# A change to a kernel

A Trainium2 kernel in raw Bass. Each change is traced through the code before it is run; then its result is given, and at the end why.

## The inputs

From the reference program:

~~~python
D_MODEL = 1024
BATCH = 1
SEQ = 2048
DEPTH = 2
DEC_BATCH = 8
DEC_SEQ = 8
PAST_LEN = 16384
PAGE_SIZE = 128
N_PAIRS = DEPTH // 2
GLA_HEADS = 4
GLA_DK = D_MODEL // 16
GLA_DV = D_MODEL // 8
GLA_RANK = 16
GLA_TAU = 16.0
RET_HEADS = 4
RET_DK = D_MODEL // 16
RET_DV = D_MODEL // 8
AB_CHUNK = 64
ROPE_BASE = 10000.0
GDN_HEADS = 8
GDN_DK = D_MODEL // 8
GDN_DV = D_MODEL // 8
CONV_W = 4
CONV_CH = GDN_HEADS * (2 * GDN_DK + GDN_DV)
GDN_CHUNK = 64
EPS = 1e-6
kernel_name = "hybrid_gla_retnet_gdn_adaln_step"
F32 = jnp.float32
_drawn_inputs = setup_inputs
def setup_inputs(seed: int = 0) -> dict:
    key = jax.random.key(seed)
    ks = jax.random.split(key, 24)
    nrm = jax.random.normal
    n_ab = 2 * GLA_HEADS * GLA_DK + 2 * GLA_HEADS * GLA_DV + GLA_RANK + 2 * RET_HEADS * RET_DK + 2 * RET_HEADS * RET_DV
    w_ab = GLA_HEADS * GLA_DV + RET_HEADS * RET_DV
    n_c = CONV_CH + GDN_HEADS * GDN_DV + 2 * GDN_HEADS
    w_c = GDN_HEADS * GDN_DV
    dt = jnp.exp(jax.random.uniform(ks[20], (N_PAIRS, GDN_HEADS), minval=np.log(1e-3), maxval=np.log(1e-1)))
    return {
        "x_prompt": nrm(ks[0], (BATCH, SEQ, D_MODEL), F32),
        "x_sample": nrm(ks[1], (DEC_BATCH, DEC_SEQ, D_MODEL), F32),
        "state_gla": 0.1 * nrm(ks[2], (N_PAIRS, DEC_BATCH, GLA_HEADS, GLA_DK, GLA_DV), F32),
        "state_ret": 0.1 * nrm(ks[3], (N_PAIRS, DEC_BATCH, RET_HEADS, RET_DK, RET_DV), F32),
        "state_delta": 0.1 * nrm(ks[4], (N_PAIRS, DEC_BATCH, GDN_HEADS, GDN_DK, GDN_DV), F32),
        "state_conv": nrm(ks[5], (N_PAIRS, DEC_BATCH, CONV_W - 1, CONV_CH), F32),
        "c_prompt": nrm(ks[6], (BATCH, D_MODEL), F32),
        "c_sample": nrm(ks[7], (DEC_BATCH, D_MODEL), F32),
        "w_ada": nrm(ks[8], (DEPTH, D_MODEL, 3 * D_MODEL), F32) * D_MODEL ** -0.5,
        "b_ada": 0.02 * nrm(ks[9], (DEPTH, 3 * D_MODEL), F32),
        "g_pre": 1.0 + 0.02 * nrm(ks[10], (DEPTH, D_MODEL), F32),
        "g_post": 1.0 + 0.02 * nrm(ks[11], (DEPTH, D_MODEL), F32),
        "w_in_ab": nrm(ks[12], (N_PAIRS, D_MODEL, n_ab), F32) * D_MODEL ** -0.5,
        "w_gla_gate_up": nrm(ks[13], (N_PAIRS, GLA_RANK, GLA_HEADS * GLA_DK), F32) * GLA_RANK ** -0.5,
        "b_gla_gate": 0.1 * nrm(ks[14], (N_PAIRS, GLA_HEADS * GLA_DK), F32),
        "g_norm_gla": 1.0 + 0.02 * nrm(ks[15], (N_PAIRS, GLA_DV), F32),
        "g_norm_ret": 1.0 + 0.02 * nrm(ks[16], (N_PAIRS, RET_DV), F32),
        "w_out_ab": nrm(ks[17], (N_PAIRS, w_ab, D_MODEL), F32) * w_ab ** -0.5,
        "w_in_c": nrm(ks[18], (N_PAIRS, D_MODEL, n_c), F32) * D_MODEL ** -0.5,
        "conv_c": nrm(ks[19], (N_PAIRS, CONV_W, CONV_CH), F32) * CONV_W ** -0.5,
        "a_log_c": jnp.log(jax.random.uniform(ks[21], (N_PAIRS, GDN_HEADS), minval=1.0, maxval=16.0)),
        "dt_bias_c": dt + jnp.log(-jnp.expm1(-dt)),
        "g_norm_c": 1.0 + 0.02 * nrm(ks[22], (N_PAIRS, GDN_DV), F32),
        "w_out_c": nrm(ks[23], (N_PAIRS, w_c, D_MODEL), F32) * w_c ** -0.5,
    }
def setup_inputs(seed=0):
    import zlib
    import numpy as np
    out = dict(_drawn_inputs(seed))
    spreads = {}
    factors = {'g_post': 3.959, 'g_norm_gla': 5.89, 'g_norm_ret': 5.768, 'g_norm_c': 7.105}
    for name, (base, spread) in spreads.items():
        noise = np.random.default_rng([zlib.crc32(name.encode()), seed]).standard_normal(out[name].shape)
        drawn = base * np.exp(spread * noise) if base else spread * noise
        out[name] = __import__('jax').numpy.asarray(drawn.astype(out[name].dtype))
    for name, factor in factors.items():
        out[name] = (out[name] * factor).astype(out[name].dtype)
    return out
~~~

## The kernel

This version passes the check below. Parts that the changes do not touch are left out, as marked.

~~~python
from contextlib import ExitStack
import numpy as np
import concourse.bass as bass
from concourse import mybir
F32 = mybir.dt.float32
BF16, F16 = mybir.dt.bfloat16, mybir.dt.float16
ALU = mybir.AluOpType
ACT = mybir.ActivationFunctionType
P = 128
D = 1024
KT = D // P
BLK = 512
# ... lines 13 to 17 left out
H = 8
# ... lines 19 to 25 left out
HB = 64
C9 = 1 + NSEQ
LEVELS = (2, 4, 8, 16, 32)
# ... lines 29 to 101 left out
class Steps:
# ... lines 103 to 106 left out
    def link(self, ins, tick=None):
# ... lines 108 to 110 left out
        if tick:
            self.eng.sem_inc(tick, 1)
# ... lines 113 to 117 left out
def wait_apart(eng, sem, value, tick):
    wait(eng, sem, value)
    eng.sem_inc(tick, 1)
# ... lines 121 to 147 left out
class Cond:
    CH = 6
    def __init__(self, nc, ph, layer, io, modT, w, mod, gpre, gpost, gp, gs, cT, ident, sel, sel_s, psM, psT, psG):
        self.nc, self.layer, self.io, self.modT = nc, layer, io, modT
        self.w, self.mod, self.gpre, self.gpost, self.gp, self.gs, self.cT = w, mod, gpre, gpost, gp, gs, cT
# ... lines 153 to 157 left out
        self.small_in, self.mm, self.chain, self.mod_ready = s("c_small_in"), s("c_mm"), s("c_chain"), s("c_mod_ready")
# ... lines 159 to 164 left out
    def load(self, eng, n):
        if n >= self.ring:
            eng.wait_ge(self.mm, n - self.ring + 1)
        src = self.io["w_ada"][self.layer].rearrange("(k p) n -> p k n", p=P)[:, :, n * 512:(n + 1) * 512]
        eng.dma_start(self.w[n % self.ring], src).then_inc(self.w_in[n % self.ring], 16)
    def load_halves(self, eng, j):
        if 2 * j >= self.ring:
            eng.wait_ge(self.mm, 2 * j - self.ring + 2)
# ... lines 173 to 184 left out
    def pair(self, pe, j, ks=range(KT)):
# ... lines 186 to 188 left out
        before = [i for i in range(j) if self.psM[i] is self.psM[j]]
# ... lines 190 to 197 left out
        if KT - 1 in ks:
            last.then_inc(self.mm, 2)
    def add(self, dve, n):
        part = self.part(n)
        dve.wait_ge(self.mm, n + 1)
# ... lines 203 to 237 left out
    def gates(self, act, js=range(4)):
        for j in js:
            act.wait_ge(self.spread, j + 1)
            dst, rows = (self.gp, P) if j < 2 else (self.gs, NS)
            act.activation(dst[:, (j % 2) * 512:(j % 2 + 1) * 512], self.psG[j][0:rows, :], ACT.Copy).then_inc(self.gate_ready, 1)
    def store(self, sp):
# ... lines 244 to 246 left out
        sp.dma_start(self.io["gate_s"][self.layer], self.gs).then_inc(self.out, 16)
class Prep:
    def __init__(self, nc, ph, layer, x_prompt, x_sample, modT, ident, nt, pst, keep, room=None):
# ... lines 250 to 267 left out
        self.half_set, self.tick = s("half_set"), s("tick")
# ... lines 269 to 295 left out
    def rstd(self, pool, t, par, n):
        wait_apart(pool, self.sq, t + 1, self.tick)
# ... lines 298 to 319 left out
    def first_low(self, act, modT_ready, m_a, m_v, hi):
# ... lines 321 to 324 left out
        def scaled(k):
            act.activation(raw[:, k, :], raw[:, k, :], ACT.Identity,
                           bias=m[:, self.layer, k, 0:1], scale=m[:, self.layer, 8 + k, 0:1]).then_inc(m_a, 1)
# ... lines 328 to 366 left out
    def modulate_low(self, act, t):
# ... lines 368 to 370 left out
        for k in range(4):
            last = act.activation(self.hf[:, k, :], self.pst[0][:, k * P:(k + 1) * P], ACT.Identity,
                                  bias=m[:, self.layer, k, 0:1], scale=m[:, self.layer, 8 + k, 0:1])
# ... lines 374 to 549 left out
def product(nc, dst, lhs, rhs, before=lambda k: None):
# ... lines 551 to 555 left out
def phase_in_ab(nc, io, modT, seq):
# ... lines 557 to 584 left out
    RING, G = 4, 11 + 4 * TPB
    bank = ph.banks([f"b{i}" for i in range(RING)])
# ... lines 587 to 603 left out
    mm, evac = ph.sem("mm"), ph.sem("evac")
# ... lines 605 to 611 left out
    rows_out = RowWeights(ph, io["w_out_ab"], io["keep32"], [a[:].rearrange("p k n -> p (k n)") for a in weights.stage],
                          ((mm, G * (nb - 1)), (prep.lo_done, nt + 1)))
# ... lines 614 to 658 left out
    def _(sp):
# ... lines 660 to 762 left out
        sp.wait_ge(mm, G * nb)
# ... lines 764 to 776 left out
    def _(pool):
# ... lines 778 to 782 left out
        pool.wait_ge(cond.mm, 4)
# ... lines 784 to 815 left out
    def _(act):
# ... lines 817 to 842 left out
        def groups(b, n, next_square, first=False, rows_at={}):
            chain.turn(2 * b)
            for q, g in enumerate(order(n)):
                src = bank[q % RING]
                act.wait_ge(mm, b * G + q + 1)
# ... lines 848 to 865 left out
                if g == 6:
                    act.wait_ge(evac, RING + b * G + 7)
                    chain.link(act.activation(l[:, :, 0:n], y[:, :, 0:n], ACT.Abs))
                    chain.link(act.activation(l[:, :, 0:n], l[:, :, 0:n], ACT.Exp, scale=-1.0))
                    act.activation(l[:, :, 0:n], l[:, :, 0:n], ACT.Ln, bias=1.0).then_inc(gate_l, 1)
                if g == 9:
                    act.wait_ge(centred, b + 1)
                    wait(act, r_done, b)
                    act.activation(eq[:, :, 0:n], y[:, :, 0:n], ACT.Exp, scale=1.0 / TAU)
                    act.activation(ek[:, :, 0:n], y[:, :, 0:n], ACT.Exp, scale=-1.0 / TAU)
                    if n == BLK:
                        mid = l[:].rearrange("p g (t n) -> p g t n", n=P)[:, :, :, P // 2 - 1]
                        act.activation(dec[:, :, 0:2].rearrange("p t g -> p g t"), mid, ACT.Exp, scale=1.0 / TAU).then_inc(decays, 1)
                    else:
                        last = l[:, :, 0:n].rearrange("p g (s n) -> p g s n", n=LSEQ)[:, :, :, LSEQ - 1]
                        act.activation(dec_s[:, 0:2, :], last, ACT.Exp, scale=1.0 / TAU).then_inc(decays, 1)
# ... lines 882 to 1016 left out
    def _(pe):
# ... lines 1018 to 1039 left out
        def groups(b, n, next_tiles, first=False):
# ... lines 1041 to 1043 left out
            for q, g in enumerate(order(n)):
# ... lines 1045 to 1077 left out
                last.then_inc(mm, 1)
# ... lines 1079 to 1088 left out
class Finish:
    def __init__(self, nc, ph, banks, w_src, stage, dst_p, dst_s, w=None):
# ... lines 1091 to 1107 left out
        self.half_set, self.tick = s("half_set"), s("tick")
# ... lines 1109 to 1115 left out
    def project(self, pe, t, n, half, heads=range(H)):
        if 0 in heads:
            wait(pe, self.gated, t)
        for h in heads:
# ... lines 1120 to 1123 left out
        if H - 1 in heads:
# ... lines 1125 to 1129 left out
    def rstd(self, pool, t, n):
        pool.wait_ge(self.sq, 2 * t + 2)
        pool.tensor_tensor(self.ms[0:n, 0:1], self.ss[0:n, 0:1], self.ss[0:n, 1:2], ALU.add).then_inc(self.ms1, 1)
        wait_apart(pool, self.ms1, t + 1, self.tick)
# ... lines 1134 to 1147 left out
    def project_sample(self, pe, t, heads=range(H)):
        if 0 in heads:
            pe.wait_ge(self.gated, t)
        for h in heads:
# ... lines 1152 to 1156 left out
        if H - 1 in heads:
# ... lines 1158 to 1190 left out
class Early:
    def __init__(self, nc, ph, src, raw, x, xn, banks, mhalf, ident, modT, modT_ready, out, tmp):
# ... lines 1193 to 1197 left out
        self.x_in, self.sq, self.msd, self.rsd, self.xnd, self.tr, self.done, self.tick = (
            s(f"e_{n}") for n in ("x_in", "square", "mean", "rstd", "normed", "turned", "raw", "tick"))
# ... lines 1200 to 1212 left out
    def rstd(self, pool, t):
        wait_apart(pool, self.sq, t + 1, self.tick)
# ... lines 1215 to 1217 left out
    def norm(self, act, t):
        act.wait_ge(self.rsd, t + 1)
        act.activation(self.xn, self.x, ACT.Copy, scale=self.rs[:, t:t + 1]).then_inc(self.xnd, 1)
# ... lines 1221 to 1231 left out
    def scale_low(self, act):
        act.wait_ge(self.modT_ready, 1)
        act.wait_ge(self.done, TPB)
        for k in range(4):
            act.activation(self.raw[:, k, :], self.raw[:, k, :], ACT.Identity, bias=self.m[:, k, 0:1], scale=self.m[:, 8 + k, 0:1]
# ... lines 1237 to 1276 left out
def phase_mix_ab(nc, io, seq):
# ... lines 1278 to 1294 left out
    S = ph.sb("S", [P, PAIRS, DV])
# ... lines 1296 to 1316 left out
    fin = Finish(nc, ph, (y0, y1), None, None, io["x1"], io["x1_s"], io["rows_out"])
# ... lines 1318 to 1356 left out
    def _(sp):
# ... lines 1358 to 1394 left out
        sp.wait_ge(cond.mm, 6)
# ... lines 1396 to 1411 left out
    def _(pool):
# ... lines 1413 to 1418 left out
        def rstd(t, n):
            wait_apart(pool, var_ready, t + 1, fin.tick)
# ... lines 1421 to 1438 left out
    def _(act):
# ... lines 1440 to 1443 left out
        def oT_copy(t, n):
            act.wait_ge(o_turned, t + 1)
            wait(act, fin.yp, 2 * t)
            for i in range(2):
                last = act.activation(fin.oT_hi[:, 4 * i:4 * i + 4, 0:n], turned_o(i, n), ACT.Copy, scale=gn[:, i:i + 1])
# ... lines 1449 to 1496 left out
    def _(dve):
# ... lines 1498 to 1517 left out
        def stats(t, n, src):
            for h in range(H):
                last = dve.bn_stats(st[0:n, h, :], src(h))
            chain.link(last, tick=fin.tick)
# ... lines 1522 to 1613 left out
        dve.wait_ge(cond.mm, 6)
# ... lines 1615 to 1622 left out
    def _(pe):
# ... lines 1624 to 1630 left out
        def scores(t, par):
            wait_apart(pe, oT_ready, t - 1, fin.tick)
# ... lines 1633 to 1746 left out
class Pairs:
    ROWS = P // 4
    def __init__(self, nc, ph, x_prompt, x_sample, modT, ident, nt, pst, keep, hf_b, diff, rooms, h_s):
# ... lines 1750 to 1759 left out
        self.hf_a, self.hf_v, self.half_set, self.tick = s("hf_low"), s("hf_high"), s("half_set"), s("tick")
# ... lines 1761 to 1780 left out
    def rstd(self, pool, q):
        n, par = self.n(q), q % 2
        wait_apart(pool, self.sq, q + 1, self.tick)
# ... lines 1784 to 1802 left out
    def low(self, act, q):
        act.wait_ge(self.tr, q + 1)
        wait(act, self.hf_free, self.set_of(q))
        for k in range(4):
            last = act.activation(self.side(q)[:, k, :], self.pst[0][:, k * P:(k + 1) * P], ACT.Identity,
                                  bias=self.m[:, k, 0:1], scale=self.m[:, 8 + k, 0:1])
# ... lines 1809 to 1888 left out
def phase_in_c(nc, io, modT, seq):
# ... lines 1890 to 1959 left out
    G = len(ORDER)
    N = nb * G
# ... lines 1962 to 1993 left out
    def _(sp):
# ... lines 1995 to 2034 left out
        for n in range(N + 1):
# ... lines 2036 to 2038 left out
            if n < N:
# ... lines 2040 to 2048 left out
            if n < N:
# ... lines 2050 to 2089 left out
        for i in range(2):
            sp.wait_ge(acc_out[i], 32 * N // 2)
# ... lines 2092 to 2096 left out
    def _(pool):
# ... lines 2098 to 2123 left out
        for n in range(N + 1):
            b, p = divmod(n, G)
            if n < N and unit(n) is not None:
# ... lines 2127 to 2129 left out
            if n < N and unit(n) is not None:
# ... lines 2131 to 2133 left out
            if n < N:
# ... lines 2135 to 2141 left out
    def _(act):
# ... lines 2143 to 2161 left out
        def tap(n, side):
# ... lines 2163 to 2166 left out
            act.activation(acc[n % 2][:, side, :], ub[w % 2][side][:, CONV - 1:], ACT.Copy, scale=taps[:, g, CONV - 1:CONV]).then_inc(tapped[side], 1)
# ... lines 2168 to 2201 left out
        def strengths():
# ... lines 2203 to 2208 left out
            chain.link(act.activation(tmp[1], tmp[1], ACT.Exp, scale=-1.0))
# ... lines 2210 to 2226 left out
        for n in range(N + 1):
# ... lines 2228 to 2230 left out
            if n < N:
# ... lines 2232 to 2242 left out
            if n < N:
# ... lines 2244 to 2274 left out
    def _(dve):
# ... lines 2276 to 2350 left out
        for n in range(N + 1):
# ... lines 2352 to 2357 left out
            if n < N:
# ... lines 2359 to 2367 left out
            if n < N:
# ... lines 2369 to 2392 left out
    def _(pe):
# ... lines 2394 to 2507 left out
        for n in range(N):
# ... lines 2509 to 2521 left out
                token_columns(b)
            if b == LAST:
                if p == 3:
                    turn_halo()
                if p == 5:
                    cumulate()
                if p == 8:
                    turn_tails(0)
                if p == 10:
                    sample_gates()
                if p == 12:
                    turn_tails(1)
                if p == 15:
                    turn_tails(2)
        finish(N - 1)
    ph.end()
    io["keep"].close()
def phase_mix_c(nc, io, seq):
    ph = Phase(nc, "mixc")
    nt = seq // P
    names, tab = delta_tables(io)
    tv = table_views(tab, names)
    ident = io["first_tables"]["ident"]
    gn = ph.sb("gn", [P, 1])
    qkv = [first_chunks(io), ph.sb("qkv1", [P, NCH, P])]
    z = [ph.sb(f"z{i}", [P, H, DV]) for i in range(2)]
    col = [ph.sb(f"col{i}", [P, 40]) for i in range(2)]
    seg = [ph.sb(f"seg{i}", [P, H, P]) for i in range(2)]
    ebl = [ph.sb(f"ebl{i}", [P, H]) for i in range(2)]
    ktok = [ph.sb(f"ktok{i}", [P, H, P]) for i in range(2)]
    mat = {n: ph.sb(n, [P, H, P]) for n in ("vtok", "segw", "BT", "attn", "N", "X", "vn", "o1", "o", "S")}
    vtok, segw, BT, attn, N, X, vn, o1, o, S = mat.values()
    vd = X
    N0, T = ph.sb("N0", [P, H, HB]), ph.sb("T", [P, H, HB])
    Y64, sqk, sqq = N0, segw, attn
    lv = ph.sb("levels", [P, 2 * len(LEVELS), H, HB])
    BTm = {w: lv[:, 2 * i, :, :] for i, w in enumerate(reversed(LEVELS))}
    Y = {w: lv[:, 2 * i + 1, :, :] for i, w in enumerate(reversed(LEVELS))}
    ss = ph.sb("ss", [P, 2, H])
    sse = ph.sb("sse", [P, 2, H])
    rr = ph.sb("rr", [P, 2, H])
    rk2, ik = ph.sb("rk2", [P, H]), ph.sb("ik", [P, H])
    wk = [ph.sb(f"wk{i}", [P, H]) for i in range(2)]
    eps = ph.sb("eps", [P, H])
    sso = ph.sb("sso", [P, H])
    tq = [ph.sb(f"tq{i}", [P, H]) for i in range(4)]
    so = ph.sb("so", [P, H])
    A0, A1, B0, B1, C0, C1, y0, y1 = ph.banks(["A0", "A1", "B0", "B1", "C0", "C1", "y0", "y1"])
    view = lambda bank: bank[:].rearrange("p (h c) -> p h c", h=4)
    A, B, C, yv = ([view(x) for x in pair] for pair in ((A0, A1), (B0, B1), (C0, C1), (y0, y1)))
    half_view = lambda bank: bank[:].rearrange("p (h c) -> p h c", h=H)
    LY = [half_view(x)[:, 0:4] for x in (A0, C0)]
    LT = [half_view(x)[:, 0:4] for x in (B0, C1)]
    LN = [half_view(x)[:, 4:8] for x in (B0, C1)]
    L64Y, L64N = half_view(A0), half_view(A1)
    Ss = ph.sb("Ss", [P, H, NSEQ, DV])
    s = ph.sem
    gate_in, gn_in, oT_hi, init = s("gate_in"), s("gn_in"), s("oT_hi"), s("init")
    tile_in, rows_in, z_in = ([s(f"{n}{i}") for i in range(2)] for n in ("tile_in", "rows_in", "z_in"))
    k_turned, q_turned, v_turned, k_sq, q_sq = s("k_turned"), s("q_turned"), s("v_turned"), s("k_square"), s("q_square")
    ktok_ready, v_ready, k_eps, k_rs, k_rs2, wk_ready, ik_ready = (s(n) for n in (
        "ktok_ready", "v_ready", "k_eps", "k_rs", "k_rs2", "wk_ready", "ik_ready"))
    gram, qk_done, ebl_ready, lsub, lseg_ready, seg_ready, segw_ready, bt_ready, attn_ready = (s(n) for n in (
        "gram", "qk_done", "ebl_ready", "lsub", "lseg_ready", "seg_ready", "segw_ready", "bt_ready", "attn_ready"))
    n0_half, n0_ready, t0_ready, btm_ready, y_init = (s(n) for n in (
        "n0_half", "n0_ready", "t0_ready", "btm_ready", "y_init"))
    y_mm, y_ready, tn_mm, t_copied, n_copied, n_turned, n_low, n_high = (s(n) for n in (
        "y_mm", "y_ready", "tn_mm", "t_copied", "n_copied", "n_turned", "n_low", "n_high"))
    y64_mm, y64_ready, n64_mm, n64_ready = s("y64_mm"), s("y64_ready"), s("n64_mm"), s("n64_ready")
    r_mm, o1_mm, x_ready, o1_ready, v_mm, vn_ready, vd_ready, o2_mm, s_mm, o_ready, state_ready = (s(n) for n in (
        "r_mm", "o1_mm", "x_ready", "o1_ready", "v_mm", "vn_ready", "vd_ready", "o2_mm", "s_mm", "o_ready", "state_ready"))
    o_sq, so_ready, on_ready, o_turned, oT_ready, pool_chain = (s(n) for n in (
        "o_square", "so_ready", "on_ready", "o_turned", "oT_ready", "pool_chain"))
    s_in, s_out, rq_eps, rq_ready, kq_ready, rt_mm, ekl_ready, s_decayed, kseq_ready, room_clear, again_in = (s(n) for n in (
        "s_in", "s_out", "rq_eps", "rq_ready", "kq_ready", "rt_mm", "ekl_ready", "s_decayed", "kseq_ready", "room_clear", "again_in"))
    fin = Finish(nc, ph, (y0, y1), io["w_out_c"], [Ss[:, h] for h in range(H)], io["y_prompt"][0], io["y_sample"].rearrange("s l d -> (s l) d"))
    block = ph.block()
    NL = len(LEVELS)
    UNITS = D // P
    GRP, KEY_GRP = (0, 1), (1, 0)
    HALF = (slice(0, HB), slice(HB, P))
    BOTH, LOW = (0, 1), (0,)
    def gs(g):
        return slice(4 * g, 4 * g + 4)
    def heads(g):
        return [(i, 4 * g + i) for i in range(4)]
    def blocks(ap, w, odd):
        return ap.rearrange("p h (m e w) -> p h m e w", e=2, w=w)[:, :, :, odd, :]
    def nth(t, g, per=1, k=0):
        return 2 * per * t + 2 * k + g + 1
    ebl_s = ph.sb("ebl_s", [P, H, NSEQ])
    W = NSEQ * P
    lv_flat, qkv_flat = lv[:].rearrange("p l h c -> p (l h c)"), qkv[1][:].rearrange("p c n -> p (c n)")
    SLOTS = 5
    room = [(lv_flat, 0), (lv_flat, W), (lv_flat, 2 * W), (qkv_flat, 0), (qkv_flat, W)]
    kq = [a[:, at:at + W].rearrange("p (s c) -> p s c", s=NSEQ) for a, at in room]
    kq_diag = [a[:, at:at + NSEQ * (P + LSEQ)].rearrange("p (s r) -> p s r", s=NSEQ) for a, at in room]
    kseq = [a[0:NS].rearrange("n (s d) -> n s d", s=NSEQ) for a in (
        *(m[:].rearrange("p h c -> p (h c)") for m in (seg[1], segw, BT, o1, ktok[1], z[1])), qkv_flat[:, 2 * W:], qkv_flat[:, 0:W])]
    ekl = tq[0]
    eye2, eye_ready = N0[:, 0:2, :], s("eye_ready")
    R = (A[1], B[1])
    QK = (B[1], A[1])
    SHORT = LEVELS[:2]
    def turned(k, g):
        return True
    N_STEPS = [(k, g) for k in range(NL - 1) for g in range(2)]
    BY_DVE, BY_ACT = ([x for x in N_STEPS if turned(*x) == kind] for kind in (True, False))
    def n_count(t, k, g):
# ... lines 2631 to 2700 left out
    def _(pool):
        pool.memset(fin.mhalf[:], -0.5).then_inc(fin.half_set, 1)
        pool.memset(eps[:], EPS).then_inc(fin.half_set, 1)
        pool.memset(N[:], 0.0)
# ... lines 2705 to 2716 left out
        def key_scales(t, par, n):
# ... lines 2718 to 2727 left out
            for g in GRP:
                pool.wait_ge(seg_ready, nth(t, g))
                pool.tensor_tensor(segw[0:n, gs(g), 0:n], seg[par][0:n, gs(g), 0:n], bc(wk[par][0:n, gs(g)].unsqueeze(2), [n, 4, n]), ALU.mult
                                   ).then_inc(segw_ready, 1)
        def decayed_values(t, par):
            for g in GRP:
                pool.wait_ge(vn_ready, nth(t, g))
                pool.tensor_tensor(vd[:, gs(g), :], vn[:, gs(g), :], bc(seg[par][:, gs(g), P - 1:P], [P, 4, DV]), ALU.mult).then_inc(vd_ready, 1)
        def masked_levels(t, n, widths):
            pool.wait_ge(bt_ready, nth(t, 1))
            for w in widths:
                pool.tensor_tensor(BTm[w][0:n], BT[0:n, :, 0:HB], bc(tv[f"pick{w}"][0:n].unsqueeze(1), [n, H, HB]), ALU.mult
# ... lines 2740 to 2745 left out
        def out_norms(t, n, base):
            chain.turn(base)
            for g in GRP:
                c = gs(g)
                pool.wait_ge(o_sq, nth(t, g))
                wait_apart(pool, rq_ready, t + 1, fin.tick)
                chain.link(pool.tensor_tensor(tq[0][0:n, c], rr[0:n, 1, c], rr[0:n, 1, c], ALU.mult))
                chain.link(pool.tensor_tensor(tq[1][0:n, c], tq[0][0:n, c], sso[0:n, c], ALU.mult), tick=fin.tick)
                chain.link(pool.tensor_scalar(tq[2][0:n, c], tq[1][0:n, c], 1.0 / (DV * DV), EPS, ALU.mult, ALU.add))
                chain.link(pool.tensor_tensor(tq[3][0:n, c], tq[2][0:n, c], fin.mhalf[0:n, 0:4], ALU.pow))
                chain.link(pool.tensor_tensor(tq[3][0:n, c], tq[3][0:n, c], rr[0:n, 1, c], ALU.mult), tick=fin.tick)
                pool.tensor_scalar(so[0:n, c], tq[3][0:n, c], DV ** -0.5, None, ALU.mult).then_inc(so_ready, 1)
            chain.close(10)
        def sample_norms(base):
            chain.turn(base)
            pool.wait_ge(o_sq, nth(nt, 1))
            wait_apart(pool, rq_ready, nt + 1, fin.tick)
            chain.link(pool.tensor_tensor(tq[1][0:NS, :], rr[0:NS, 1, :], rr[0:NS, 1, :], ALU.mult))
            chain.link(pool.tensor_tensor(tq[1][0:NS, :], tq[1][0:NS, :], sso[0:NS, :], ALU.mult), tick=fin.tick)
            chain.link(pool.tensor_scalar(tq[2][0:NS, :], tq[1][0:NS, :], 1.0 / (DV * DV), EPS, ALU.mult, ALU.add))
            chain.link(pool.tensor_tensor(tq[3][0:NS, :], tq[2][0:NS, :], fin.mhalf[0:NS, :], ALU.pow))
            chain.link(pool.tensor_tensor(tq[3][0:NS, :], tq[3][0:NS, :], rr[0:NS, 1, :], ALU.mult), tick=fin.tick)
# ... lines 2768 to 2780 left out
        def body(t, par, base, next_half, x_half, n2=P):
# ... lines 2782 to 2790 left out
            if n2 != P:
                pool.wait_ge(tn_mm, nth(t, 1, NL, NL - 1))
# ... lines 2793 to 2820 left out
        residual(nt - 1, 1, nt // 2, P)
        fin.rstd_sample(pool, nt)
    @block.scalar
    def _(act):
        def weights_hi(units):
            for u in units:
                act.wait_ge(fin.weights.stage_in[u], 16)
                act.activation(fin.weights.w[0][:, :, u * P:(u + 1) * P], fin.weights.stage[u][:], ACT.Copy).then_inc(fin.weights.hi_done, 1)
        def last_decay(t, par, half, n):
            act.wait_ge(rows_in[par], 16 * (half + 1))
            if not isinstance(t, int) or t >= 2:
                act.wait_ge(state_ready, nth(t - 2, 1))
            if n == P:
                act.activation(ebl[par][:], seg[par][:, :, P - 1], ACT.Exp).then_inc(ebl_ready, 1)
            else:
                act.activation(ebl_s[:], seg[par][:, :, 0:n].rearrange("p h (s l) -> p h s l", l=LSEQ)[:, :, :, LSEQ - 1], ACT.Exp
                               ).then_inc(ebl_ready, 1)
        def decays(t, par, n, g):
            act.wait_ge(lseg_ready, t + 1)
            act.activation(seg[par][0:n, gs(g), 0:n], seg[par][0:n, gs(g), 0:n], ACT.Exp).then_inc(seg_ready, 1)
        def key_squares(t, par, n, g):
            act.wait_ge(k_turned, nth(t, KEY_GRP[g]))
            for i, h in heads(g):
                last = act.activation(sqk[0:n, h, :], B[g][0:n, i, :], ACT.Square, accum_out=ss[0:n, 0, h:h + 1])
            last.then_inc(k_sq, 1)
        def key_copy(t, par, n, g):
            act.activation(ktok[par][0:n, gs(g), :], B[g][0:n], ACT.Copy).then_inc(ktok_ready, 1)
        def query_squares(t, n):
            wait(act, rq_eps, t)
            for g in GRP:
                act.wait_ge(q_turned, nth(t, g))
                for i, h in heads(g):
                    last = act.activation(sqq[0:n, h, :], B[g][0:n, i, :], ACT.Square, accum_out=ss[0:n, 1, h:h + 1])
                last.then_inc(q_sq, 1)
        def evacuate(t, k, g, halves, widths):
            w = widths[k]
            last_width = k == len(widths) - 1
            act.wait_ge(tn_mm, nth(t, g, NL, k))
            if not last_width or w == LEVELS[-1]:
                rows = HALF[0] if last_width or halves == LOW else slice(0, P)
                act.activation(blocks(T[rows, gs(g), :], w, 0), blocks(LT[g][rows], w, 0), ACT.Copy).then_inc(t_copied, 1)
            if last_width:
                act.activation(N[HALF[0], gs(g), HALF[0]], LN[g][HALF[0]], ACT.Copy).then_inc(n_low, 1)
            elif not turned(k, g):
                act.activation(blocks(N0[rows, gs(g), :], w, 1), blocks(LN[g][rows], w, 1), ACT.Copy).then_inc(n_copied, 1)
        def levels(t, halves, widths, beside=lambda k: None):
            evacuate(t, 0, 0, halves, widths)
            beside(0)
            for k in range(1, len(widths)):
                evacuate(t, k - 1, 1, halves, widths)
                evacuate(t, k, 0, halves, widths)
# ... lines 2872 to 2879 stand in the diff
                for i, h in heads(g):
                    last = act.activation(o1[0:n, h, :], C[g][0:n, i, :], ACT.Copy, scale=col[par][0:n, 16 + h:17 + h])
                last.then_inc(o1_ready, 1)
        def new_values(t, n, par):
            act.wait_ge(wk_ready, t + 1)
            for g in GRP:
                act.wait_ge(v_mm, nth(t, g))
                for i, h in heads(g):
                    last = act.activation(vn[0:n, h, :], A[g][0:n, i, :], ACT.Copy, scale=wk[par][0:n, h:h + 1])
                last.then_inc(vn_ready, 1)
        def out_squares(t, n, junk=sqk):
            for g in GRP:
                act.wait_ge(o_ready, nth(t, g))
                for i, h in heads(g):
                    last = act.activation(junk[0:n, h, :], o[0:n, h, :], ACT.Square, accum_out=sso[0:n, h:h + 1])
                last.then_inc(o_sq, 1)
        def oT_copy(t, n):
            for g in GRP:
                act.wait_ge(o_turned, nth(t, g))
                act.activation(fin.oT_hi[:, gs(g), 0:n], yv[g][:, :, 0:n], ACT.Copy, scale=gn[:, 0:1]).then_inc(oT_hi, 1)
        def body(t, par, next_half, n2=P):
            early = t if isinstance(t, int) else 2
            nxt = 1 - par
            def beside(k):
                if k == 1 and early >= 2:
                    fin.square(act, t - 2, P, 1)
                if early == 0:
                    weights_hi([3 + k])
                if k >= 3:
                    decays(t + 1, nxt, n2, k - 3)
            last_decay(t + 1, nxt, next_half, n2)
            levels(t, BOTH, LEVELS, beside)
            key_squares(t + 1, nxt, n2, 1)
            across(t)
            key_copy(t + 1, nxt, n2, 1)
            key_squares(t + 1, nxt, n2, 0)
            key_copy(t + 1, nxt, n2, 0)
            if early >= 1:
                oT_copy(t - 1, P)
            first_outputs(t, P, par)
            new_values(t, P, par)
            out_squares(t, P)
            if early >= 1:
                fin.square(act, t - 1, P, 0)
            query_squares(t + 1, n2)
        for g in KEY_GRP:
            key_squares(0, 0, P, g)
            key_copy(0, 0, P, g)
        last_decay(0, 0, 0, P)
        for g in GRP:
            decays(0, 0, P, g)
# ... lines 2931 to 2940 left out
        def past_outputs(g):
            act.wait_ge(rt_mm, 4 * (g + 1))
            for i, h in heads(g):
                last = act.activation(vn[HB:HB + NS, h, :], R[g][HB:HB + NS, i, :], ACT.Copy, scale=col[0][HB:HB + NS, 16 + h:17 + h])
# ... lines 2945 to 2957 left out
    def _(dve):
# ... lines 2959 to 2968 left out
        def scaled_values(t, n):
            for g in GRP:
                dve.wait_ge(ik_ready, t + 1)
                dve.wait_ge(v_turned, nth(t, g))
                dve.tensor_tensor(vtok[0:n, gs(g), :], C[g][0:n], bc(ik[0:n, gs(g)].unsqueeze(2), [n, 4, P]), ALU.mult).then_inc(v_ready, 1)
        def key_products(t, par, n, halves):
            for g in GRP:
                dve.wait_ge(segw_ready, nth(t, g))
                dve.wait_ge(gram, nth(t, g))
                for e in halves:
                    rows, n_c = HALF[e], (n if e == 0 else HB)
                    last = dve.tensor_tensor(BT[rows, gs(g), 0:n_c], B[g][rows, :, e * HB:e * HB + n_c],
                                             segw[rows, gs(g), e * HB:e * HB + n_c], ALU.mult)
                last.then_inc(bt_ready, 1)
            for g in GRP:
                dve.wait_ge(bt_ready, nth(t, g))
                dve.tensor_tensor(N0[0:n, gs(g), :], BT[0:n, gs(g), 0:HB], bc(tv["pick1"][0:n].unsqueeze(1), [n, 4, HB]), ALU.mult
                                  ).then_inc(n0_half, 1)
            for g in GRP:
                dve.wait_ge(n0_half, nth(t, g))
                dve.tensor_tensor(N0[0:n, gs(g), :], N0[0:n, gs(g), :], bc(tv["eye_h"][0:n].unsqueeze(1), [n, 4, HB]), ALU.add
                                  ).then_inc(n0_ready, 1)
            for g in GRP:
                dve.wait_ge(n0_ready, nth(t, g))
                dve.transpose(T[0:n, gs(g), :].rearrange("p h c -> p (h c)"), N0[0:n, gs(g), :].rearrange("p h c -> p (h c)")
                              ).then_inc(t0_ready, 1)
        def attention(t, par, n, g, bank):
            dve.wait_ge(qk_done, nth(t, g))
            dve.tensor_tensor(attn[0:n, gs(g), 0:n], bank[0:n, :, 0:n], seg[par][0:n, gs(g), 0:n], ALU.mult).then_inc(attn_ready, 1)
        def y_part(t, k, g, halves, widths):
            w = widths[k]
            rows = HALF[0] if halves == LOW else slice(0, P)
            eye = blocks(tv["eye_h"][rows].unsqueeze(1), w, 0)
            dve.wait_ge(y_mm, nth(t, g, NL, k))
            dve.tensor_tensor(blocks(Y[w][rows, gs(g), :], w, 0), blocks(LY[g][rows], w, 0),
                              bc(eye, [HB if halves == LOW else P, 4, HB // (2 * w), w]), ALU.add).then_inc(y_ready, 1)
        def n_part(t, k, g, halves, widths):
            if k < len(widths) - 1 and turned(k, g):
                rows = HALF[0] if halves == LOW else slice(0, P)
                dve.wait_ge(t_copied, nth(t, g, NL, k))
                dve.transpose(N0[rows, gs(g), :].rearrange("p h c -> p (h c)"), T[rows, gs(g), :].rearrange("p h c -> p (h c)")
                              ).then_inc(n_turned, 1)
            elif k == len(widths) - 1 and 1 in halves:
                dve.wait_ge(tn_mm, nth(t, g, NL, k))
                dve.tensor_copy(N[HALF[1], gs(g), HALF[1]], LN[g][HALF[1]]).then_inc(n_high, 1)
        def levels(t, halves, widths, between, after):
            y_part(t, 0, 0, halves, widths)
            y_part(t, 0, 1, halves, widths)
            n_part(t, 0, 0, halves, widths)
            for k in range(1, len(widths)):
                y_part(t, k, 0, halves, widths)
                n_part(t, k - 1, 1, halves, widths)
                between(k)
                n_part(t, k, 0, halves, widths)
                y_part(t, k, 1, halves, widths)
# ... lines 3024 to 3031 stand in the diff
                    dve.wait_ge(r_mm, nth(t, g))
                else:
                    dve.wait_ge(rt_mm, 4 * (g + 1))
                dve.wait_ge(v_ready, nth(t, g))
                for i, h in heads(g):
                    last = dve.scalar_tensor_tensor(X[0:n, h, :], bank[g][0:n, i, :], col[par][0:n, 24 + h:25 + h], vtok[0:n, h, :],
                                                    ALU.mult, ALU.add)
                last.then_inc(x_ready, 1)
        def output(t, n, bank):
            for g in GRP:
                dve.wait_ge(o2_mm, nth(t, g))
                dve.wait_ge(o1_ready, nth(t, g))
                dve.tensor_tensor(o[0:n, gs(g), :], bank[g][0:n], o1[0:n, gs(g), :], ALU.add).then_inc(o_ready, 1)
        def state(t, par):
            for g in GRP:
                dve.wait_ge(s_mm, nth(t, g))
                for i, h in heads(g):
                    last = dve.scalar_tensor_tensor(S[:, h, :], S[:, h, :], ebl[par][:, h:h + 1], C[g][:, i, :], ALU.mult, ALU.add)
                last.then_inc(state_ready, 1)
        def gate(t, par, half, n):
            dve.wait_ge(z_in[par], 16 * (half + 1))
            for g in GRP:
                dve.wait_ge(so_ready, nth(t, g))
                for i, h in heads(g):
                    last = dve.scalar_tensor_tensor(o[0:n, h, :], o[0:n, h, :], so[0:n, h:h + 1], z[par][0:n, h, :], ALU.mult, ALU.mult)
                last.then_inc(on_ready, 1)
        def oT_rest(t, n):
            for g in GRP:
                dve.wait_ge(oT_hi, nth(t, g))
                dve.scalar_tensor_tensor(fin.oT_lo[:, gs(g), 0:n], yv[g][:, :, 0:n], gn[:, 0:1], fin.oT_hi[:, gs(g), 0:n],
                                         ALU.mult, ALU.subtract).then_inc(oT_ready, 1)
        def gated(t, n, i):
            if i == 0:
                dve.wait_ge(fin.rsd, t + 1)
                wait(dve, fin.done, t)
            c = slice(i * 512, (i + 1) * 512)
            last = dve.scalar_tensor_tensor(fin.y[0:n, c], fin.banks[i][0:n, :], fin.rs[0:n, 0:1], fin.gate[0:n, c], ALU.mult, ALU.mult)
            if i == 1:
                last.then_inc(fin.gated, 1)
        def body(t, par, z_half, n2=P):
            early = t if isinstance(t, int) else 2
            nxt = 1 - par
            def between(k):
                if k >= 3:
                    attention(t, par, P, k - 3, QK[k - 3])
            def after(k):
                if k >= 3 and early >= 2:
                    gated(t - 2, P, k - 3)
            levels(t, BOTH, LEVELS, between, after)
            if early >= 1:
                gate(t - 1, nxt, z_half, P)
# ... lines 3083 to 3093 left out
            if n2 != P:
                dve.tensor_copy(attn[HALF[1], :, 0:NS], bc(tv["eye_h"][HALF[1]].unsqueeze(1), [HB, H, NS]))
                for g in GRP:
# ... lines 3097 to 3143 left out
        dve.wait_ge(tn_mm, nth(nt, 1, NL, 1))
# ... lines 3145 to 3153 left out
        for g in GRP:
            dve.wait_ge(vn_ready, nth(nt, g))
            for i, h in heads(g):
                last = dve.tensor_scalar(vd[0:NS, h, :], vn[0:NS, h, :], ekl[0:NS, h:h + 1], None, ALU.mult)
            last.then_inc(vd_ready, 1)
        for g in GRP:
            dve.wait_ge(o2_mm, nth(nt, g))
            dve.tensor_copy(o[0:NS, gs(g), :], B[g][0:NS]).then_inc(o_ready, 1)
# ... lines 3162 to 3174 left out
    def _(pe):
        mm, turn = nc.tensor.matmul, nc.tensor.transpose
        def project(t, n, part):
            fin.project(pe, t, n, part // 2, range(4 * (part % 2), 4 * (part % 2) + 4))
        def turn_k(t, par, half, n, g):
            pe.wait_ge(tile_in[par], 32 * (half + 1) if not isinstance(t, int) or t else 16)
            if t and g == 1:
                pe.wait_ge(attn_ready, nth(t - 1, 0))
            elif t:
                pe.wait_ge(t_copied, nth(t - 1, 0, NL, NL - 1))
                inverse_ready(t - 1, 0)
            for i, h in heads(g):
                last = turn(B[g][0:n, i, :], qkv[par][:, 8 + h, 0:n], ident)
            last.then_inc(k_turned, 1)
        def grams(t, par, n):
            for g in GRP:
                pe.wait_ge(ktok_ready, nth(t, KEY_GRP[g]))
                for i, h in heads(g):
                    last = mm(B[g][0:n, i, 0:n], qkv[par][:, 8 + h, 0:n], qkv[par][:, 8 + h, 0:n], start=True, stop=True)
                last.then_inc(gram, 1)
        def turn_v(t, par, n):
            for g in GRP:
                wait(pe, o1_ready, nth(t - 1, g) if not isinstance(t, int) or t else 0)
                for i, h in heads(g):
                    last = turn(C[g][0:n, i, :], qkv[par][:, 16 + h, 0:n], ident)
                last.then_inc(v_turned, 1)
        def turn_q(t, par, n):
            for g in GRP:
                pe.wait_ge(bt_ready, nth(t, g))
                for i, h in heads(g):
                    last = turn(B[g][0:n, i, :], qkv[par][:, h, 0:n], ident)
                last.then_inc(q_turned, 1)
        def query_keys(t, par, n, g, bank, part=(0, 1)):
            if 0 in part:
                pe.wait_ge(q_sq, nth(t, 1))
            for i, h in heads(g):
                if i // 2 in part:
                    last = mm(bank[0:n, i, 0:n], qkv[par][:, 8 + h, 0:n], qkv[par][:, h, 0:n], start=True, stop=True)
            if 1 in part:
                last.then_inc(qk_done, 1)
        def turn_o(t, n):
            wait(pe, fin.gated, t)
            for g in GRP:
                pe.wait_ge(on_ready, nth(t, g))
                for i, h in heads(g):
                    last = turn(yv[g][:, i, 0:n], o[0:n, h, :], ident[0:n, 0:n])
                last.then_inc(o_turned, 1)
        def inverse_ready(t, g):
            pe.wait_ge(n_low, nth(t, g))
            pe.wait_ge(n_high, nth(t, g))
        def y_product(t, k, g, halves, widths):
            w = widths[k]
            pe.wait_ge(btm_ready, NL * t + k + 1)
            if k == 0:
                wait_apart(pe, t0_ready, nth(t, g), fin.tick)
            else:
                wait_apart(pe, t_copied, nth(t, g, NL, k - 1), fin.tick)
            for i, h in heads(g):
                for e in halves:
                    rows = HALF[e]
                    last = mm(LY[g][rows, i, :], BTm[w][rows, h, :], T[rows, h, :], start=True, stop=True)
            last.then_inc(y_mm, 1)
        def tn_products(t, k, g, halves, widths):
            w = widths[k]
            last_width = k == len(widths) - 1
            if k == 0:
                pe.wait_ge(n0_ready, nth(t, g))
            else:
                pe.wait_ge(n_turned if turned(k - 1, g) else n_copied, n_count(t, k - 1, g))
            wait_apart(pe, y_ready, nth(t, g, NL, k), fin.tick)
            for i, h in heads(g):
                for e in halves:
                    rows = HALF[e]
                    if not last_width or (w == LEVELS[-1] and e == 0):
                        last = mm(LT[g][rows, i, :], N0[rows, h, :], Y[w][rows, h, :], start=True, stop=True)
                    if last_width or not turned(k, g):
                        last = mm(LN[g][rows, i, :], Y[w][rows, h, :], N0[rows, h, :], start=True, stop=True)
            last.then_inc(tn_mm, 1)
        def levels(t, halves, widths, beside):
            if t:
                pe.wait_ge(o_ready, nth(t - 1, 1))
                pe.wait_ge(state_ready, nth(t - 1, 1))
            pe.wait_ge(v_ready, nth(t, 1))
            y_product(t, 0, 0, halves, widths)
            y_product(t, 0, 1, halves, widths)
            beside(0, 0)
            pe.wait_ge(q_sq, nth(t, 0))
            tn_products(t, 0, 0, halves, widths)
            beside(0, 1)
            for k in range(1, len(widths)):
                y_product(t, k, 0, halves, widths)
                tn_products(t, k - 1, 1, halves, widths)
                beside(k, 0)
                tn_products(t, k, 0, halves, widths)
# ... lines 3269 to 3285 stand in the diff
            for g in GRP:
                for i, h in heads(g):
                    last = mm(C[g][:, i, :], qkv[par][:, h, :], S[:, h, :], start=True, stop=True)
                last.then_inc(o1_mm, 1)
# ... lines 3290 to 3296 stand in the diff
        def values(t, n):
            for g in GRP:
                pe.wait_ge(x_ready, nth(t, g))
                for i, h in heads(g):
                    last = mm(A[g][0:n, i, :], N[0:n, h, 0:n], X[0:n, h, :], start=True, stop=True)
                last.then_inc(v_mm, 1)
        def attend(t, n, bank):
            for g in GRP:
                pe.wait_ge(vn_ready, nth(t, g))
                for i, h in heads(g):
                    last = mm(bank[g][0:n, i, :], attn[0:n, h, 0:n], vn[0:n, h, :], start=True, stop=True)
                last.then_inc(o2_mm, 1)
        def states(t, par):
            for g in GRP:
                pe.wait_ge(v_ready, nth(t + 1, g))
                pe.wait_ge(vd_ready, nth(t, g))
                for i, h in heads(g):
                    last = mm(C[g][:, i, :], ktok[par][:, h, :], vd[:, h, :], start=True, stop=True)
                last.then_inc(s_mm, 1)
        def body(t):
            par, nxt = t % 2, 1 - t % 2
            half, n2 = (t + 1) // 2, P if t + 1 < nt else NS
            def beside(k, part):
                if k < 2 and t >= 2:
                    fin.project(pe, t - 2, P, 1, [4 + 2 * k + part])
                if k in (2, 3):
                    query_keys(t, par, P, k - 2, QK[k - 2], (part,))
                if k == 4 and part == 1:
# ... lines 3325 to 3335 stand in the diff
            if t >= 1:
                wait(pe, fin.weights.lo_done, UNITS)
                pe.wait_ge(oT_ready, nth(t - 1, 1))
                fin.project(pe, t - 1, P, 0, range(0, 4))
            turn_v(t + 1, nxt, n2)
            attend(t, P, A)
            if t >= 1:
                fin.project(pe, t - 1, P, 0, range(4, 8))
            states(t, par)
            turn_q(t + 1, nxt, n2)
            if t >= 1:
                fin.project(pe, t - 1, P, 1, range(0, 4))
            if t == nt - 1:
                for g in GRP:
                    query_keys(t + 1, nxt, n2, g, B[g])
                fin.project(pe, t - 1, P, 1, range(4, 6))
        for g in KEY_GRP:
            turn_k(0, 0, 0, P, g)
        turn_v(0, 0, P)
        grams(0, 0, P)
        turn_q(0, 0, P)
        pe.wait_ge(init, 1)
        pe.wait_ge(y_init, 1)
        for t in range(nt):
            body(t)
        def past(h):
            pe.wait_ge(kq_ready, h + 1)
            for q_ in range(NSEQ):
                last = mm(R[h // 4][:, h % 4, :], kq[h % SLOTS][:, q_, :], Ss[:, h, q_, :], start=q_ == 0, stop=q_ == NSEQ - 1)
            last.then_inc(rt_mm, 1)
        def sample_attend():
            for g in GRP:
                pe.wait_ge(vn_ready, nth(nt, g))
                pe.wait_ge(o1_ready, nth(nt, g))
                for i, h in heads(g):
                    last = mm(B[g][0:NS, i, :], attn[:, h, 0:NS], vn[:, h, :], start=True, stop=True)
                last.then_inc(o2_mm, 1)
        def sample_state(h):
            pe.wait_ge(kseq_ready, h + 1)
            pe.wait_ge(vd_ready, nth(nt, h // 4))
            if h >= 2:
                pe.wait_ge(state_ready, 2 * nt + h - 1)
            for q_ in range(NSEQ):
                last = mm((A, C)[h % 2][q_ // 4][:, q_ % 4, :], kseq[h][:, q_, :], vd[0:NS, h, :], start=True, stop=True)
            last.then_inc(s_mm, 1)
        pe.wait_ge(o_ready, nth(nt - 1, 1))
        pe.wait_ge(state_ready, nth(nt - 1, 1))
        pe.wait_ge(v_ready, nth(nt, 1))
        pe.wait_ge(s_in, 16 * H)
        y_product(nt, 0, 0, LOW, SHORT)
        y_product(nt, 0, 1, LOW, SHORT)
        fin.project(pe, nt - 2, P, 1, [6, 7])
        past(0)
        pe.wait_ge(attn_ready, nth(nt, 1))
# ... lines 3390 to 3465 left out
~~~

## The check

Each version is built for the chip and then run in the instruction-level simulator with its race detector on. The run must end, and the outputs must be finite and agree with the reference within bounds. A version can fail by a data race, a semaphore race, a deadlock, NaN or inf, wrong values, a read of memory that it has not written, or a refusal by the build. The simulator fills memory that was never written with NaN and refuses most reads of bytes that still belong to an earlier tile. The race detector takes semaphore waits and drains, with what follows from them, as order. Queue order serves between TensorE's matmuls and transposes, except in the row-tile case below; on another engine it does not order a compute instruction's write after an earlier compute instruction's read, whatever the distance. It also counts as data races, when nothing orders them, two engines on one PSUM bank and 32-partition quadrant, reads included; two matmuls from different row tiles of one tiling mode into one bank and quadrant; and two Pool instructions in which different Q7 cores both read or both write the same 16 partitions, the cores being counted from each operand's start partition. A wait on an engine's compute instruction covers its earlier compute instructions. Most reads of SBUF or PSUM bytes last written under another tensor's name are refused, padding included.

## Change 1, to the kernel above

~~~diff
--- before.py
+++ after.py
@@ -2872,8 +2872,9 @@
                 beside(k)
             evacuate(t, len(widths) - 1, 1, halves, widths)
         def across(t):
-            act.wait_ge(y64_mm, t + 1)
-            act.activation(Y64[HALF[1]], L64Y[HALF[1]], ACT.Copy, scale=-1.0).then_inc(y64_ready, 1)
+            for g in GRP:
+                act.wait_ge(y64_mm, nth(t, g))
+                act.activation(Y64[HALF[1], gs(g), :], L64Y[HALF[1], gs(g), :], ACT.Copy, scale=-1.0).then_inc(y64_ready, 1)
         def first_outputs(t, n, par):
             for g in GRP:
                 act.wait_ge(o1_mm, nth(t, g))
@@ -3024,8 +3025,9 @@
                 after(k)
             n_part(t, len(widths) - 1, 1, halves, widths)
         def across(t):
-            dve.wait_ge(n64_mm, t + 1)
-            dve.tensor_copy(N[HALF[0], :, HALF[1]], L64N[HALF[0]]).then_inc(n64_ready, 1)
+            for g in GRP:
+                dve.wait_ge(n64_mm, nth(t, g))
+                dve.tensor_copy(N[HALF[0], gs(g), HALF[1]], L64N[HALF[0], gs(g), :]).then_inc(n64_ready, 1)
         def corrected(t, par, n, bank):
             for g in GRP:
                 if n == P:
@@ -3269,17 +3271,28 @@
                 y_product(t, k, 1, halves, widths)
                 beside(k, 1)
             tn_products(t, len(widths) - 1, 1, halves, widths)
-        def across_y(t):
+        def y64(h):
+            return mm(L64Y[HALF[1], h, :], BT[HALF[0], h, HALF[1]], T[HALF[0], h, :], start=True, stop=True)
+        def n64(h):
+            return mm(L64N[HALF[0], h, :], Y64[HALF[1], h, :], N[HALF[1], h, HALF[1]], start=True, stop=True)
+        def across_first(t):
+            wait_apart(pe, t_copied, nth(t, 0, NL, NL - 1), fin.tick)
+            for i, h in heads(0):
+                last = y64(h)
+            last.then_inc(y64_mm, 1)
+        def across_both(t):
             wait_apart(pe, t_copied, nth(t, 1, NL, NL - 1), fin.tick)
-            for h in range(H):
-                last = mm(L64Y[HALF[1], h, :], BT[HALF[0], h, HALF[1]], T[HALF[0], h, :], start=True, stop=True)
-            last.then_inc(y64_mm, 1)
-        def across_n(t):
-            for g in GRP:
-                inverse_ready(t, g)
-            wait_apart(pe, y64_ready, t + 1, fin.tick)
-            for h in range(H):
-                last = mm(L64N[HALF[0], h, :], Y64[HALF[1], h, :], N[HALF[1], h, HALF[1]], start=True, stop=True)
+            inverse_ready(t, 0)
+            wait_apart(pe, y64_ready, nth(t, 0), fin.tick)
+            for i in range(4):
+                y_last, n_last = y64(4 + i), n64(i)
+            y_last.then_inc(y64_mm, 1)
+            n_last.then_inc(n64_mm, 1)
+        def across_last(t):
+            inverse_ready(t, 1)
+            wait_apart(pe, y64_ready, nth(t, 1), fin.tick)
+            for i, h in heads(1):
+                last = n64(h)
             last.then_inc(n64_mm, 1)
         def state_outputs(t, par):
             inverse_ready(t, 1)
@@ -3290,7 +3303,7 @@
         def state_keys(t, par):
             for g in GRP:
                 if g == 1:
-                    pe.wait_ge(n64_ready, t + 1)
+                    pe.wait_ge(n64_ready, nth(t, 1))
                 for i, h in heads(g):
                     last = mm(A[g][:, i, :], qkv[par][:, 8 + h, :], S[:, h, :], start=True, stop=True)
                 last.then_inc(r_mm, 1)
@@ -3325,11 +3338,12 @@
                     turn_k(t + 1, nxt, half, n2, 1)
             levels(t, BOTH, LEVELS, beside)
             turn_k(t + 1, nxt, half, n2, 0)
-            across_y(t)
+            across_first(t)
             state_outputs(t, par)
+            across_both(t)
             if t >= 1:
                 turn_o(t - 1, P)
-            across_n(t)
+            across_last(t)
             state_keys(t, par)
             grams(t + 1, nxt, n2)
             values(t, P)
~~~

### Trace

1. The hunks, in order.
- ScalarE `across`: one copy of `L64Y[HALF[1]]` (bank A0) into `Y64` (= `N0`) becomes two, per `gs(g)`; waits `y64_mm`, increments `y64_ready`, both now twice per tile.
- VectorE `across`: one copy of `L64N[HALF[0]]` (bank A1) into `N` becomes two; waits `n64_mm`, increments `n64_ready`.
- TensorE: `across_y` and `across_n` become `across_first`, `across_both`, `across_last`; banks A0, A1; semaphores `t_copied`, `n_low`, `n_high`, `y64_ready`, `y64_mm`, `n64_mm`, `fin.tick`.
- `state_keys`: the `n64_ready` wait becomes `nth(t, 1)`.
- TensorE `body`: order is `across_first`, `state_outputs`, `across_both`, `turn_o`, `across_last`, `state_keys`.

2. Semaphore counts. `nth(t, g) = 2t + g + 1`: t=0 gives 1, 2; t=7 gives 15, 16; `nt = 2048 // 128 = 16`, so t=15 gives 31, 32. TensorE increments `y64_mm` once in `across_first` and once in `across_both`, reaching 2t+1 and 2t+2. `n64_mm` rises once in `across_both` and once in `across_last`. `y64_ready` and `n64_ready` rise twice per tile. The `t_copied` waits at t=0 are `nth(0, 0, 5, 4) = 9` and `nth(0, 1, 5, 4) = 10`, and `evacuate` increments `t_copied` on all ten steps because `w == LEVELS[-1]` on the last. Every printed wait matches its producer. Any further use of these semaphores in the sample part is left out.

3. Deadlock? ScalarE order: `levels`, `key_squares(t+1, 1)`, `across`, `key_copy`, and later `first_outputs`, which waits on `o1_mm`. `across` g=1 waits for `y64_mm >= 2t+2`, from `across_both`. That function needs `t_copied` 10t+10 and `n_low` (both from ScalarE `levels`, earlier), `n_high` (VectorE `levels`) and `y64_ready >= 2t+1` (ScalarE `across` g=0, which needs only `across_first`). `state_outputs` in front of it shows `inverse_ready(t, 1)`; the rest of its head is not printed. `turn_o(t-1)` waits on `on_ready` from VectorE `gate`, which follows `levels`; the place of VectorE `across` in its `body` is left out. No cycle appears in the printed lines.

4. Bank geometry. `half_view` cuts a 512-column fp32 bank into 8 heads of 64 columns. Heads 0-3 are columns 0-255, heads 4-7 are columns 256-511 of the same bank. `L64Y[HALF[1]]` is A0, partitions 64-127 (quadrants 2, 3). `L64N[HALF[0]]` is A1, partitions 0-63 (quadrants 0, 1). The Trainium skill, PSUM — Partial Sum Buffer, states that a different address in the same bank and quadrant still collides, so both head groups count as one resource.

5. Bank A0, TensorE against ScalarE across. ScalarE g=0 reads A0 after `act.wait_ge(y64_mm, nth(t, g))`. TensorE next writes A0 in `y64(4 + i)`. Can the two overlap? `wait_apart(pe, y64_ready, nth(t, 0), fin.tick)` stands before the loop, and `y64_ready` is attached to the copy itself. Closed by that wait. ScalarE g=1 reads after `y_last`; the next A0 write is `A[0]` in `state_keys`, behind `wait_apart(pe, y64_ready, nth(t, 1), fin.tick)` in `across_last`. Ordered as well.

6. Bank A0, `across_first` against earlier readers. `LY[0]` is A0 heads 0:4, read by VectorE `y_part(t, 4, 0)`. `tn_products(t, 4, 0)` waits for that `y_ready` value earlier in the TensorE stream. Group 1 uses `LY[1]` in C0, not A0. The earlier `t_copied` wait (9 instead of 10) suffices for the operands: `y64(h)` for h 0-3 reads `T[HALF[0], h]`, written by `evacuate(t, 4, 0)`, increment 10t+9. `BT` is covered by `btm_ready` following `bt_ready`.

7. Row tiles in `across_both`. `y64` takes operands from partitions 0-63, `n64` from partitions 64-127: different row tiles, now interleaved. Do they share a bank? `y64` writes A0 and `n64` writes A1, so no. `state_outputs` writes C0 and C1 with 128 rows, other banks again.

8. `Y64` aliases `N0`. ScalarE g=0 writes `N0[64:128, 0:4]`; its last reader is `tn_products(t, 4, 0)`, earlier on TensorE than the matmul carrying `y64_mm`, and matmuls complete in program order. ScalarE g=1 writes `N0[64:128, 4:8]` after `tn_products(t, 4, 1)` by the same chain, while `n64(0..3)` reads only heads 0-3 of SBUF. Disjoint bytes.

9. Bank A1, earlier reader. `QK[1] = A[1]` is read by VectorE `attention(t, g=1)` in `between(4)`. `n64(0..3)` moved earlier. `inverse_ready(t, 0)` waits on `n_high` from `n_part(t, 4, 0)`, which VectorE issues after `between(4)`; a wait on a compute instruction covers the engine's earlier compute instructions. Closed.

10. Bank A1, VectorE `across` g=0 against `across_last`. At t=0: `n_last.then_inc(n64_mm, 1)` sets `n64_mm` to 1. VectorE passes `dve.wait_ge(n64_mm, nth(t, g))` and reads `L64N[HALF[0], gs(0), :]`: A1, quadrants 0-1, columns 0-255, then raises `n64_ready` to 1. TensorE goes on to `across_last` (no `turn_o` at t=0) and writes `n64(4..7)`: A1, quadrants 0-1, columns 256-511. What orders those writes after the VectorE read?
- `inverse_ready(t, 1)`: `n_low` comes from ScalarE `levels`, `n_high` from `n_part(t, 4, 1)`, the end of VectorE `levels`. VectorE `across` depends on `across_both`, which follows `state_outputs` and its own `inverse_ready(t, 1)`, so `n_high` necessarily precedes the copy.
- `y64_ready >= 2`: ScalarE copy g=1, which waits only on `y64_mm`. No knowledge of the VectorE copy passes through it.
- For t >= 1, `turn_o` waits on `fin.gated` and `on_ready`; `gate` is printed straight after `levels`, and `gated(t-2)` runs inside it. At t=0 `turn_o` is skipped altogether.
- The only printed wait on `n64_ready` is in `state_keys`, after `across_last`.

In the other direction, the VectorE copy waits only for `n64_mm >= 1`, not for the `across_last` matmuls. Neither access is ordered before the other. TensorE writes and VectorE reads the same bank and quadrants, which the check counts as a race even on disjoint columns. The old code had all eight `n64` matmuls ahead of one copy, so this pair is new.

11. `state_keys`. g=0 writes A0, covered in step 5. g=1 writes A1 after `n64_ready >= 2t+2`, which covers both VectorE copies and the `N` writes that `values` reads later. `fin.tick` gains extra increments; no printed line waits on it.

12. Operands. Sliced shapes are [64, 4, 64] on both sides of each copy, fp32, ScalarE and VectorE reading PSUM with one PSUM input. No new allocation or semaphore, nothing for the build to refuse.

13. Weighing. Counts, bank A0, the row tiles and the aliasing of `N0` close on printed lines, and no deadlock shows. Step 10 remains: the VectorE copy of `L64N[HALF[0], gs(0), :]` and the matmuls `n64(4..7)` share bank A1, quadrants 0-1, with no wait between them, already at tile 0 and on any schedule. The forecast is a data race, a PSUM bank conflict on A1.

Verdict before the run: it fails with a data race (chance of passing: 5 in 100).

### Result

The version failed with a data race.

~~~text
PsumBankConflict: PSUM bank conflict (core 0): PE WRITE(mixc_A1) and the earlier DVE READ(mixc_A1) both use PSUM bank 1, partitions 0-31, and nothing orders them: the earlier instruction is DVE instruction #2070 and engine PE is only synchronized with DVE instructions through #2067.
Prior Instruction I-21674 : DVE TensorCopy wait:S[mixc_n64_mm]>=1 out=[dt.float32@mixc_N_set+64:[[1024, 64], [128, 4], [1, 64]]] in=[dt.float32@mixc_A1_set:[[512, 64], [1, 256]]]  update:S[mixc_n64_ready]++1
Current Instruction I-22916 :  PE Matmult out=[dt.float32@mixc_A1_set+256:[[512, 64], [1, 64]]] in=[dt.float32@mixc_N_set+66112:[[1024, 64], [1, 64]], dt.float32@mixc_N0_set+33024:[[512, 64], [1, 64]]] start_tensor_calc=True stop_tensor_calc=True tile_size=(64, 64) tile_position=(64, 0) 
~~~

## Trying a fix

Step 10 found it: the read with `mixc_n64_mm`>=1 is VectorE's group-0 copy at tile 0, and the matmul at `mixc_A1_set+256` is `n64(4)` in `across_last`. TensorE must wait for `n64_ready` at `nth(t, 0)` before that loop, keeping both halves split.

~~~diff
--- before.py
+++ after.py
@@ -3291,4 +3291,5 @@
         def across_last(t):
             inverse_ready(t, 1)
+            pe.wait_ge(n64_ready, nth(t, 0))
             wait_apart(pe, y64_ready, nth(t, 1), fin.tick)
             for i, h in heads(1):
~~~

`n64_ready` reaches 2t+1 with the group-0 copy, so `n64(4..7)` follow that read; group 1 stays behind `n64_mm` 2t+2. The copy needs only `across_both`, so the wait likely closes no cycle, though VectorE's place for `across` is left out. Bank A0 already has its matching `y64_ready` wait. The remaining risk is a second race that the first one hid, or a left-out use of the doubled counts. Chance of passing: 87 in 100.

The patched version passed the check.

The pass confirms that the added wait closes the reported pair, that the doubled counts fit the left-out lines and that the check finds no second fault behind the first; the patched version was not run on a chip. The patch cures the fault. The two-part copies and their counts stay; what is given up is running `n64(4..7)` beside the group-0 copy. The forecast guessed at VectorE's left-out `body` lines, and said so. Only the copy's own wait is for `across_both` alone: in VectorE's queue it also stands behind `levels` and, from tile 1 on, `gate`.

## Why change 1 failed

The rule comes from the Trainium skill, PSUM — Partial Sum Buffer: two engines that access one bank and quadrant at the same time collide even on disjoint columns. Before the change, the single VectorE copy waited for all eight `n64` matmuls, and `state_keys` awaited that copy before writing the bank again.

On a chip an overlap raises `PSUM_COLLISION` and colliding reads return wrong data (not run).

The trace in hindsight. One remark in step 3 is false: `state_outputs` is printed in full, its `inverse_ready(t, 1)` in the diff and its loop in the listing directly after, so it has no unprinted wait. The verdict did not rest on that remark. Step 10 decided it, resting on the geometry of step 4. It had no printed position for VectorE `across` in `body`; the message settles that nothing orders the pair at tile 0. Step 6 assumed the `btm_ready` increment, which is left out. The message does not test the doubts about the sample part (step 2) and deadlock (step 3); the patched version keeps the same increments and instruction order, adds one wait, and ran to the end. The trace named no second fault, and the run showed none.

To carry over. When a PSUM evacuation is split by head group so that TensorE can run ahead, check whether the groups share a bank and quadrant. If they do, waits must order the earlier group's copy and the later group's matmuls, or the groups must go to different banks or quadrants, because disjoint columns do not separate them.
